# A change to a kernel

A Trainium2 kernel in raw Bass for eight cores. Each change is traced through the code before it is run; then its result is given, and at the end why.

## The inputs

From the reference program:

~~~python
D_MODEL = 1024
BATCH = 1
SEQ = 1024
DEPTH = 1
CHUNK = 64
MEM_LEN = 256
Q_BLOCK = 128
FOX_HEADS = 8
FOX_HEAD_DIM = 64
FOX_WIDTH = FOX_HEADS * FOX_HEAD_DIM
FORGET_BIAS = 2.0
SSM_GROUP = 16
SSM_WIDTH = 512
SSM_GROUPS = SSM_WIDTH // SSM_GROUP
SSM_STATE = 64
DT_MIN = 1e-3
DT_MAX = 1e-1
CA_HEADS = 8
CA_HEAD_DIM = 64
CA_WIDTH = CA_HEADS * CA_HEAD_DIM
CA_LEFT_CHUNKS = 8
CA_BAND = (CA_LEFT_CHUNKS + 1) * CHUNK
REL_MIN = -(CHUNK - 1)
REL_MAX = 4 * CHUNK
N_REL = REL_MAX - REL_MIN + 1
N_BRANCH = 3
XA_HEADS = 4
XA_HEAD_DIM = D_MODEL // XA_HEADS
D_FF = 2816
CONV_WIDTH = 3
DN_ALPHA = (2 * DEPTH) ** 0.25
DN_BETA = (8 * DEPTH) ** -0.25
LN_EPS = 1e-5
NEG_INF = -1e30
_SPLITS = (FOX_WIDTH, FOX_WIDTH, FOX_WIDTH, FOX_HEADS, SSM_WIDTH,
           CA_WIDTH, CA_WIDTH, CA_WIDTH, D_MODEL, D_MODEL, D_MODEL)
N_IN = sum(_SPLITS)
kernel_name = "hybrid_fox_s5_chunkattn_deepnorm"
~~~

The reference program's inputs, by name, type and shape, before any split over the cores:

~~~text
x: float32 [1, 1024, 1024]
mem: float32 [1, 256, 1024]
w_in: float32 [1, 1024, 6664]
b_in: float32 [1, 6664]
ssm_lambda_re: float32 [1, 32, 64]
ssm_lambda_im: float32 [1, 32, 64]
ssm_log_dt: float32 [1, 32]
ssm_b_re: float32 [1, 32, 64, 16]
ssm_b_im: float32 [1, 32, 64, 16]
ssm_c_re: float32 [1, 32, 16, 64]
ssm_c_im: float32 [1, 32, 16, 64]
ssm_d: float32 [1, 512]
ca_rel_bias: float32 [1, 8, 320]
w_fox_o: float32 [1, 512, 1024]
w_ssm_glu: float32 [1, 512, 2048]
w_ca_o: float32 [1, 512, 1024]
w_o: float32 [1, 1024, 1024]
xa_wq: float32 [1, 1024, 1024]
xa_wkv: float32 [1, 1024, 2048]
xa_wo: float32 [1, 1024, 1024]
ffn_w_up: float32 [1, 1024, 5632]
ffn_conv_w: float32 [1, 3, 2816]
ffn_conv_b: float32 [1, 2816]
ffn_w_down: float32 [1, 2816, 1024]
ln_g: float32 [1, 3, 1024]
ln_b: float32 [1, 3, 1024]
~~~

## The kernel

This version passes the check below. Parts that the changes do not touch are left out, as marked.

~~~python
from contextlib import ExitStack
import concourse.bass as bass
from concourse import mybir
F32 = mybir.dt.float32
F32R = mybir.dt.float32r
BF16 = mybir.dt.bfloat16
ALU = mybir.AluOpType
ACT = mybir.ActivationFunctionType
AXX = mybir.AxisListType.X
CORES = 8
P = 128
D = 1024
S = 1024
KD = D // P
HALF = 512
HD = 64
HEADS = 8
PAIRS = HEADS // 2
# ... lines 19 to 29 left out
MEM = 256
# ... lines 31 to 46 left out
PC = 4 * 256
STAGES = (("su", 2), ("fk", 2), ("fv", 2), ("ck", 2), ("cv", 2), ("fq", 2), ("cq", 2), ("gs", 4),
          ("glu", 4), ("gate", 8), ("foxo", 2), ("cao", 2), ("km", 4), ("wo", 4), ("vm", 3), ("xq", 4),
          ("vl", 1), ("xo", 4),
# ... lines 51 to 58 left out
PAIR_LIST = []
for _name, _count in STAGES[5:]:
    if _name in ("glu", "foxo", "cao"):
        PAIR_LIST += [(_name, j, [2 * SLOT0[_name] + j]) for j in range(2 * _count)]
    elif _name == "down":
        PAIR_LIST += [(_name, j, [2 * SLOT0[_name] + 6 * j + h for h in range(6)]) for j in range(4)]
    else:
        PAIR_LIST += [(_name, j, [2 * (SLOT0[_name] + j), 2 * (SLOT0[_name] + j) + 1])
                      for j in range(_count)]
PAIR0 = {}
for _m, (_name, _j, _) in enumerate(PAIR_LIST):
    PAIR0.setdefault(_name, _m)
PAIR_PIECE = {m: pcs for m, (_, _, pcs) in enumerate(PAIR_LIST)}
STAGE_PAIRS = {n: [m for m, (s, _, _) in enumerate(PAIR_LIST) if s == n] for n, _ in STAGES[5:]}
SLOT_END = {q // 2: m for m, pcs in PAIR_PIECE.items() for q in pcs}
def ring_place(q):
    return q % RING
EXTRA_HOMES = ((7, PAIR0["cao"]), (8, PAIR0["km"] - 1), (9, PAIR0["km"] - 1), (10, PAIR0["km"] - 1), (11, PAIR0["km"] - 1),
               (12, PAIR0["vl"]), (13, PAIR0["xo"]))
def homes():
    place, gate = {n: n % RAW_A for n in range(NA)}, {}
    free = [(-1, b) for b in range(7)] + sorted((m, b) for b, m in EXTRA_HOMES)
    for n in range(NA, N_SLOTS):
        gate[n], place[n] = free.pop(0)
        free = sorted(free + [(SLOT_END[n], place[n])])
    return place, gate
HOME, HOME_GATE = homes()
def pair_bank(m):
    name, j, _ = PAIR_LIST[m]
    if name == "vl":
        return 2
    if name in ("gs", "glu", "gate", "foxo", "cao"):
        return (2, 4, 5)[m % 3]
    if name in ("up", "down"):
        return 4 + (m - PAIR0["up"]) % 4
    return 4 + m % 2
# ... lines 95 to 100 stand in the diff
    return sum((PAIR_LIST[k][0] in ACT_EMPTIES) == act for k in range(m + 1))
X_BANK, XT_BANK, XV_BANK = (0, 1, 4, 5, 6), (7, 6), (0, 1)
CK_CHUNK = CAK // 2
BLOCKS = [(0, "u", 0, b) for b in range(NPB)] + [(f // 2, "o", f, 0) for f in range(4)]
BLOCKS += [(1, "u", 1, b) for b in range(NPB)]
OUTER = 6
OWN0, U1 = NPB, NPB + 4
SU_BLOCKS = len(BLOCKS)
for _s in range(2):
    BLOCKS += [(SLOT0["fk"] + _s, "fk", 2 * _s + f, c) for f in range(2) for c in range(2)]
for _s in range(2):
    BLOCKS += [(SLOT0["fv"] + _s, "fv", _s, b) for b in range(8)]
for _s in range(2):
    BLOCKS += [(SLOT0["ck"] + _s, "ck", 2 * _s + f, c) for f in range(2) for c in range(2)]
for _s in range(2):
    BLOCKS += [(SLOT0["cv"] + _s, "cv", _s, b) for b in range(6)]
FIRST = {}
for _j, (_s, _, _, _) in enumerate(BLOCKS):
    FIRST.setdefault(_s, _j)
N_BLOCKS = len(BLOCKS)
SPLIT_AFTER = {FIRST.get(_s + 1, N_BLOCKS) - 1: _s for _s in range(1, NA)}
SPLIT_AFTER[U1 + 2] = 0
def block_bank(j):
# ... lines 124 to 132 left out
for _t, _b in enumerate([1, 1, 2, 2, 3, 3] + [4, 4, 5, 6, 7, 8, 9, 10, 10, 11]):
# ... lines 134 to 136 left out
UNITS = [("fox", -1)] + [("fox", h) for h in range(HEADS)] + [("ca", -1)] + [("ca", h) for h in range(HEADS)]
N_UNITS = len(UNITS)
STEPS = [[0]] + [[2 * i + 1, 2 * i + 2] for i in range(PAIRS)]
STEPS += [[HEADS + 1 + u for u in step] for step in STEPS]
FIRST_FILL = STAGE_PAIRS["gs"][0]
_gs, _glu, _gate, _foxo = (STAGE_PAIRS[n] for n in ("gs", "glu", "gate", "foxo"))
# ... lines 143 to 147 left out
B_COL = {"fk": 0, "ck": 4, "fv": 8, "cv": 12, "su": 16, "fq": 20, "cq": 24, "gate": 28}
# ... lines 149 to 152 left out
HW = P // PAIRS
MB_RING = 4
def gate_tile(m):
    stage, j, _ = PAIR_LIST[m]
# ... lines 157 to 169 left out
def hybrid_layer(nc, xT, x_own, memT, w_slots, w_ff, b_ff, b_cols, su_bias, valid_u, valid_k, fox_halo_mask,
                 ca_mask, ca_halo_mask, halo_on, g_row, b_row, back_count, lam_re, lam_im, log_dt, b_re, b_im, c_re, c_im,
                 ssm_d, rel, rel_halo, conv, ln_cols, cum_scratch, out):
    with ExitStack() as ctx:
        sem = lambda name: ctx.enter_context(nc.semaphore(name))
        base, KB = 16512, 1024
        def at(name, kb, cols, dt=F32):
            return nc.alloc_sbuf_tensor_at(name, [P, cols], dt, offset=base + int(kb * KB))
        XH, XL = at("XH", 0, KD * NX, F32R), at("XL", 32.25, KD * NX, F32R)
        WH, WL = at("WH", 80.5, RING * PC, F32R), at("WL", 96.5, RING * PC, F32R)
        KTF, VF = at("KTF", 112.5, PAIRS * S), at("VF", 128.5, 8 * HALF)
        KTC, VC = at("KTC", 144.5, PAIRS * CAK), at("VC", 155.5, 6 * HALF)
# ... lines 182 to 189 left out
        UTOK = at("UTOK", 144.5625, NPB * HALF)
        WF = at("WF", 159, KD * FFC, F32R)
        MG_ = at("MAGS", 136.5, ST * P)
        R12 = at("R12", 159, 2 * ST * 2 * NPB)
        ZZ = at("ZZ", 161, 2 * ST * NPB)
        SS = at("SS", 162.5, 2 * ST * NPB)
        HT_ = at("HORNER", 164, 2 * ST * NPB)
        IDN, ONES = at("IDN", 184, P), at("ONES", 184.5, P)
        IDB, CMB = at("IDB", 185, P, BF16), at("CMB", 185.25, P, BF16)
        BC, WARM = at("BC", 185.5, 52), at("WARM", 185.71875, 1)
        CONV, LNC = at("CONV", 185.75, FF_TILES * 4), at("LNC", 186.125, 4 * KD)
        DC = at("DC", 186.375, 8)
        MX = at("MX", 186.5, 8)
        UOWN = at("UOWN", 186.5625, PAIRS * OWN)
        PRM = at("PRM", 188.625, ST * NPRM)
        SP = at("SP", 189.75, 24 * ST)
        BT, CT = at("BT", 191.25, 4 * 256), at("CT", 195.25, ST * 64)
        BP = at("BP", 199.25, 2 * 512)
        GT = at("GT", 203.25, 2 * 448)
        VK8 = at("VK8", 203.25, S)
        VROW, SUB = at("VROW", 203.25, PRIOR), at("SUB", 191.25, HALF)
        VROWR, SUBH, SUBL = at("VROWR", 161, PRIOR, F32R), at("SUBH", 193.25, HALF, F32R), at("SUBL", 164.5, HALF, F32R)
        BACKN = at("BACKN", 167, P)
# ... lines 213 to 220 stand in the diff
        SBH = at("SBH", 40.25, S)
        MBH, MBT = at("MBH", 171.625, S), at("MBT", 175.75, S)
        HT = at("HT", 48.25, 2 * P)
        GATES = at("GATES", 49.5, 24 * OWN)
        TG = at("TG", 62, 2 * 2 * OWN)
        QF, QC = at("QF", 175.75, PAIRS * OWN), at("QC", 177.8125, PAIRS * OWN)
        OF, OC = at("OF", 179.875, PAIRS * OWN), at("OC", 181.9375, PAIRS * OWN)
        XRES = at("XRES", 167.5, KD * OWN)
        QBD = {"fox": at("QBDF", 205.3125, PAIRS * HW), "ca": at("QBDC", 205.8125, PAIRS * HW)}
        CAM, CAMH = at("CAM", 188.75, CAQ), at("CAMH", 191.25, CAH)
# ... lines 231 to 236 stand in the diff
        MXX = at("MXX", 56, 4 * (XH_HEADS + 1))
        SXH, HTX = at("SXH", 41.25, MEM), at("HTX", 42.25, 2 * 8)
        QBX = at("QBX", 42.5, 64)
        XF = at("XF", 44.5, KD * OWN)
        LNT = at("LNT", 49.5, 4 * OWN)
        HP = at("HP", 112.5, FF_TILES * QN)
        CV, GL = at("CV", 62, 2 * QN), at("GL", 63, 2 * QN)
# ... lines 244 to 249 stand in the diff
        v4 = lambda t, k, c, n: t[:, :].rearrange("p (k c n) -> p k c n", k=k, c=c)
        xh, xl = v3(XH, KD, NX), v3(XL, KD, NX)
        oxp, hp = v3(OXP, KD, OWN), v3(HP, FF_TILES, QN)
        gates, tg = v3(GATES, 24, OWN), v4(TG, 2, 2, OWN)
        uown, qf, qc, of, oc = (v3(t, PAIRS, OWN) for t in (UOWN, QF, QC, OF, OC))
        rt, sq, xf, qx, mgd, xres = (v3(t, KD, OWN) for t in (RT, SQ, XF, QX, MGD, XRES))
        ktf, ktc, vf, vc = v3(KTF, PAIRS, S), v3(KTC, PAIRS, CAK), v3(VF, 8, HALF), v3(VC, 6, HALF)
        pt = v4(PT, 2, 8, OWN)
        vt = v4(VT, ST, 2, VN)
        utok = v3(UTOK, NPB, HALF)
        pair_out = lambda m, w=OWN: bank(PAIR_BANK[m])[:, 0:2 * w].rearrange("p (f n) -> p f n", f=2)
        def wh(q):
            return WH[:, ring_place(q) * PC:(ring_place(q) + 1) * PC]
        def wl(q):
            return WL[:, ring_place(q) * PC:(ring_place(q) + 1) * PC]
        def loads_before(n):
            return sum(HOME[k] == HOME[n] for k in range(1, n + 1))
        def raw_piece(q):
            return RAWS[HOME[q // 2]][:, q % 2 * PC:(q % 2 + 1) * PC]
        params, wff_loaded, sub_loaded = sem("params_loaded"), sem("ff_weights_loaded"), sem("su_bias_loaded")
        sub_hi, sub_lo = sem("su_bias_hi"), sem("su_bias_lo")
        xraw = [sem(f"x_loaded{k}") for k in range(KD)]
        x_hi, x_lo, wff_hi, wff_lo = sem("x_hi"), sem("x_lo"), sem("ff_hi"), sem("ff_lo")
        raw = [sem(f"w_loaded{b}") for b in range(len(RAWS))]
        w0_hi, w0_lo, w_hi, w_lo = sem("w_first_hi"), sem("w_first_lo"), sem("w_hi"), sem("w_lo")
        rates, ff_lo = sem("rates_loaded"), sem("forget_remainders")
        pair_done, pr_act, pr_dve = sem("pair_done"), sem("pair_emptied_by_act"), sem("pair_emptied_by_dve")
        pool_set, wff_clear, consts = sem("pool_set"), sem("ff_weights_cleared"), sem("consts_built")
        su, sa = sem("setup_dve"), sem("setup_act")
        ff_done, cum_out = sem("forget_logits_done"), sem("cum_stored")
        blk_done, blk_free = sem("block_done"), sem("block_copied")
        bt_turned, bt_copied = sem("bt_turned"), sem("bt_copied")
        mags, tt_ready, tt_turned, tj_copied = (sem("magnitudes"), sem("table_ready"), sem("table_turned"),
                                                sem("table_copied"))
        g_done, g_mult, g_used, h0 = sem("g_done"), sem("g_mult"), sem("g_used"), sem("start_state")
        bu, turned, yadd, scanned, back, h_ready, ch, y_done = (
            sem("scan_" + n) for n in ("bu", "turned", "yadd", "scanned", "back", "state", "ch", "y_done"))
        xres_loaded = sem("own_x_loaded")
        qbd_ready = sem("q_halo_ready")
        glu_sig = sem("glu_sigmoid")
        masks_in, halo_in, halo_ready, ca_ready = (sem("chunk_masks_loaded"), sem("halo_bias_loaded"),
                                                   sem("halo_bias_ready"), sem("ca_bias_ready"))
        mb_fox = [sem(f"fox_rows{b}") for b in range(MB_RING)]
        mb_ca = [sem(f"ca_bias{b}") for b in range(MB_RING)]
        halo_clear = sem("halo_bias_cleared")
        s_ready, s_sum, nmax, exp_done, rsum, p_ready = (sem("att_" + n) for n in (
            "scores", "summed", "nmax", "exp", "rsum", "p_ready"))
        t_ready, t_copied, ht_copied, pv, o_copied = (sem("att_" + n) for n in (
            "turned", "t_copied", "halo_cols", "pv", "o_copied"))
        ffs, ffa, cum_ready, b_ready = (sem("forget_logs"), sem("forget_softplus"), sem("cum_ready"),
# ... lines 300 to 305 stand in the diff
                                               "scaled", "masked")} for k in range(2)]
        ln3 = {n: sem("ln3_" + n) for n in ("params", "turned", "copied", "stats", "step", "sqrt", "ready",
                                              "normed", "scaled", "shifted")}
        xa = {n: sem("xa_" + n) for n in ("q_halo", "s", "max", "nmax", "exp", "rsum", "p", "t", "copied",
                                          "halo_cols", "pv", "out")}
        conv_step, gelu_done = sem("conv_step"), sem("gelu_done")
        out_stored = sem("out_stored")
        spv = lambda j: SP[:, ST * j:ST * j + ST]
        def last_block(n):
            return FIRST.get(n + 1, N_BLOCKS) - 1
        def split_hi(act, q):
            n, h = divmod(q, 2)
            if h == 0:
                act.wait_ge(raw[HOME[n]], 16 * loads_before(n))
                if q >= RING:
                    act.wait_ge(blk_done, last_block(n - RING // 2) + 1)
            act.activation(wh(q), raw_piece(q), ACT.Copy).then_inc(w_hi, 1)
        def split_lo(eng, q):
            eng.wait_ge(w_hi, q - 1)
            eng.tensor_tensor(wl(q), raw_piece(q), wh(q).bitcast(F32), ALU.subtract).then_inc(w_lo, 1)
        def wait_lo(eng, q):
            eng.wait_ge(w_lo, q - 1)
        wf = v3(WF, KD, FFC)
        w0_slice = lambda t, k: t(k // 4)[:, k % 4 * 256:k % 4 * 256 + 256]
        def emptied(m):
            return (pr_act if PAIR_LIST[m][0] in ACT_EMPTIES else pr_dve), emptied_count(m)
        def wait_banks(eng, m):
            if PAIR_BEFORE[m] is not None:
                eng.wait_ge(*emptied(PAIR_BEFORE[m]))
# ... lines 335 to 340 stand in the diff
            dst = pair_out(m)
            nk = x.shape[1]
            wait_banks(pe, m)
            wait_loaded(pe, m)
            for f in range(2):
                for k in range(nk):
                    if ready and f == 0 and k % 4 == 0:
                        pe.wait_ge(*ready(k // 4))
                    w = raw_piece(PAIR_PIECE[m][k // 4])
                    c0 = k % 4 * 256 + f * P
                    mm = pe.matmul(dst[:, f, :], w[:, c0:c0 + P], x[:, k, :], start=(k == 0), stop=(k == nk - 1))
            mm.then_inc(pair_done, 1)
        def pe_su_bias(pe, j):
            _, _, a, b = BLOCKS[j]
            for part in (SUBH, SUBL):
                mm = pe.matmul(bank(block_bank(j))[:, 0:256], VROWR[32:33, P * b:P * b + P],
                               part[32:33, 256 * a:256 * a + 256], start=False, stop=(part is SUBL))
            mm.then_inc(blk_done, 1)
        def pe_first(pe):
            pe.wait_ge(wff_lo, 1)
            for k in range(KD):
                pe.wait_ge(x_lo, k + 1)
                for x_ in (xh, xl):
# ... lines 364 to 378 left out
        def pe_own(pe, j):
            s, _, a, _ = BLOCKS[j]
            if j == OWN0 + 2:
                pe.wait_ge(raw[HOME[1]], 16)
            pe.wait_ge(blk_free, bank_before(j) + 1)
            for k in range(KD):
                w = raw_piece(2 * s + k // 4)
# ... lines 386 to 389 left out
        def pe_block(pe, j):
# ... lines 391 to 395 left out
            dst = bank(block_bank(j))
            for k in range(KD):
                q, kk = 2 * s + k // 4, k % 4
                if kind in ("u", "fv", "cv"):
                    p0 = {"u": P * b, "fv": K0 + P * b, "cv": CA0 + (64 + P * (b - 1) if b else 0)}[kind]
                    w = slice(kk * 256, kk * 256 + 256)
                    for x_, w_ in ((xh, wh), (xh, wl), (xl, wh)):
                        mm = pe.matmul(dst[:, 0:256], x_[:, k, p0:p0 + P], w_(q)[:, w],
                                       start=(k == 0 and x_ is xh and w_ is wh),
                                       stop=(k == KD - 1 and x_ is xl and kind != "u"))
                else:
                    p0, n = {"fk": (K0 + HALF * b, HALF),
                             "ck": (CA0 + CK_CHUNK * b, CK_CHUNK)}[kind]
                    w = slice(kk * 256 + a % 2 * P, kk * 256 + a % 2 * P + P)
                    for i, (w_, x_) in enumerate(((wh, xh), (wh, xl), (wl, xh))):
                        mm = pe.matmul(dst[:, 0:n], w_(q)[:, w], x_[:, k, p0:p0 + n],
# ... lines 412 to 416 left out
        def act_block(act, j):
# ... lines 418 to 420 left out
            if kind in ("u", "fv", "cv"):
                dst = {"u": utok, "fv": vf, "cv": vc}[kind][:, b, 256 * a:256 * a + 256]
                act.activation(dst, src[:, 0:256], ACT.Copy).then_inc(blk_free, 1)
            else:
                dst, n, scale, col = {"o": (uown[:, a, :], OWN, 1.0, "su"),
# ... lines 426 to 429 left out
                act.activation(dst, src[:, 0:n], ACT.Identity, bias=BC[:, c:c + 1],
# ... lines 431 to 456 left out
        def pe_scan_in(pe, k):
            i, tau = divmod(k, 4)
            r = slice(32 * tau, 32 * tau + 32)
# ... lines 460 to 516 left out
        def pool_scan(pool, k):
            if k < ST:
# ... lines 519 to 524 left out
                pool.tensor_tensor(YG[:, g + OWN:g + 2 * OWN], t4(3), t4(2), ALU.subtract).then_inc(yadd, 1)
            if k:
# ... lines 527 to 532 left out
                pool.tensor_tensor(HH[:, h:h + OWN], p4(0), p4(1), ALU.subtract)
                pool.tensor_tensor(HH[:, h + OWN:h + 2 * OWN], p4(2), p4(3), ALU.add).then_inc(h_ready, 1)
        head_index = lambda u: u - 1 if UNITS[u][0] == "fox" else u - 2
        unit_of_head = lambda v: v + 1 if v < HEADS else v + 2
        score_col = lambda u: 0 if UNITS[u][1] < 0 or UNITS[u][1] % 2 == 0 else 6 * HALF
        turn_bank = lambda u, g: bank(score_col(u) // HALF + g)
        def halo_rows(t, r):
            q, e = divmod(r, 2)
            return t[HEADS * q + e:HEADS * q + HEADS:2, :]
        def prob_tile(u):
            return SBH[:, :] if UNITS[u][1] < 0 else SB[:, head_index(u) % 2 * S:(head_index(u) % 2 + 1) * S]
        def pe_scores(pe, step):
            units = STEPS[step]
# ... lines 546 to 548 left out
            if step:
                pe.wait_ge(t_copied, 2 * units[0])
            if step == 1:
                pe.wait_ge(y_done, PAIRS)
            if h < 0:
                pe.wait_ge(qbd_ready, 1 if kind == "fox" else 2)
                for c in range(0, n, HALF):
                    w = min(HALF, n - c)
                    for p in range(PAIRS):
                        g = slice(HW * p, HW * p + HW)
# ... lines 559 to 563 left out
            for c in range(0, n, HALF):
                w = min(HALF, n - c)
                last = c + w == n
                for u in units:
                    r = slice(HD * (UNITS[u][1] % 2), HD * (UNITS[u][1] % 2) + HD)
# ... lines 569 to 577 left out
        def pe_turn(pe, u, g):
# ... lines 579 to 581 left out
            for i, (col, _) in enumerate(turns(u)[g]):
                mm = pe.transpose(turn_bank(u, g)[:, i * P:(i + 1) * P], src[:, col:col + P], IDN[:, :])
            mm.then_inc(t_ready, 1)
        def act_turn(act, u, g):
# ... lines 586 to 590 left out
            if h < 0:
                c0 = (0 if kind == "fox" else P) + 16 * b0
                act.activation(HT[:, c0:c0 + 16 * n].rearrange("p (b g r) -> p b g r", g=PAIRS, r=4),
                               src.rearrange("p b (g r) -> p b g r", r=HW)[:, :, :, 0:4],
                               ACT.Copy).then_inc(t_copied, 1)
            else:
                i = head_index(u) // 2
                if i and g == 0:
                    act.wait_ge(pv, 2 * i)
                act.activation(pt[:, h % 2, b0:b0 + n, HALO:OWN], src, ACT.Copy).then_inc(t_copied, 1)
        def pool_halo_cols(pool, i):
            fox = i < PAIRS
            pool.wait_ge(t_copied, 2 if fox else 2 * (HEADS + 2))
            if i:
                pool.wait_ge(pv, 2 * i)
            c0, n, b0 = (0, 8, 0) if fox else (P, 4, 1)
            src = HT[:, c0 + 16 * b0:c0 + 16 * (b0 + n)].rearrange("p (b g q e) -> p g e b q", g=PAIRS, q=HALO, e=2)
            pool.tensor_copy(pt[:, :, 0:n, 0:HALO], src[:, i % PAIRS]).then_inc(ht_copied, 1)
        def pe_values(pe, step):
            units = STEPS[step]
# ... lines 611 to 618 left out
            first = HT[0:64, P:P + 16].rearrange("p (g q e) -> p g q e", g=PAIRS, q=HALO)
            for b in range(8 if kind == "fox" else 6):
                for u in units:
                    h = UNITS[u][1]
                    hh = h % 2
                    rows, cols = slice(HD * hh, HD * hh + HD), slice(HD * h, HD * h + HD)
# ... lines 625 to 641 left out
                    if last:
                        mm.then_inc(pv, 1)
        def act_values(act, step):
            units = STEPS[step]
# ... lines 646 to 649 left out
            act.wait_ge(pv, 2 * i + 2)
            dst, c = (of, B_COL["fv"] + p) if kind == "fox" else (oc, B_COL["cv"] + p)
            act.activation(dst[:, p, :], bank(3)[:, 0:OWN], ACT.Identity,
                           bias=BC[:, c:c + 1]).then_inc(o_copied, 1)
        def dve_rowmax(dve, u):
# ... lines 655 to 659 left out
            else:
# ... lines 661 to 663 left out
                else:
                    dve.wait_ge(ca_ready, v - HEADS + 1)
# ... lines 666 to 686 left out
        def pe_sums(pe, dst, src, w, ready, done):
            pe.wait_ge(*ready)
            for k in range(KD):
                mm = pe.matmul(dst[:, 0:w], ONES[:, :], src[:, k, :], start=(k == 0), stop=(k == KD - 1))
            mm.then_inc(done, 1)
        halves_of = lambda h: slice(4 * h, 4 * h + 4)
# ... lines 693 to 702 left out
        def dve_ln_begin(dve, which, x, w):
            ln = lns[which]
            dve.wait_ge(ln["mean"], 1)
            for h in range(2):
                dve.tensor_tensor(x[:, halves_of(h), :], x[:, halves_of(h), :],
                                  bank(0)[:, 0:w].unsqueeze(1).to_broadcast([P, 4, w]),
                                  ALU.subtract).then_inc(ln["centred"], 1)
# ... lines 710 to 752 left out
        def dve_ln_mask(dve):
            ln = lns[1]
            for h in range(2):
                ks = halves_of(h)
                dve.wait_ge(*((ln["scaled"], 4) if h else (ln["scaled0"], 1)))
                dve.tensor_scalar(xf[:, ks, 0:HALO], xf[:, ks, 0:HALO], DC[:, 6:7], None,
                                  ALU.mult).then_inc(ln["masked"], 1)
        ptx = v4(PTX, 2, 2, OWN)
        km, vm = v3(KM, KD, MEM), v3(VM, 2, D)
        x_rows = lambda u: slice(0, 2 * XH_HEADS) if u == 0 else slice(0, P)
        x_prob = lambda u: SXH[:, :] if u == 0 else SX[:, (u - 1) * MEM:u * MEM]
        x_col = lambda r, j, u: MXX[r, j * (XH_HEADS + 1) + u:j * (XH_HEADS + 1) + u + 1]
        def pe_x_scores(pe, u):
# ... lines 766 to 768 left out
            for c in chunks:
                q = QBX[:, 8 * c:8 * c + 8] if u == 0 else qx[:, c, HALO:OWN]
                mm = pe.matmul(bank(X_BANK[u])[x_rows(u), 0:MEM], q, km[:, c, :], start=(c == chunks[0]),
                               stop=(c == chunks[-1]))
            mm.then_inc(xa["s"], 1)
        def dve_x_max(dve, u):
            r = x_rows(u)
            dve.wait_ge(xa["s"], u + 1)
            dve.reduce_max(x_col(r, 0, u), bank(X_BANK[u])[r, 0:MEM], AXX).then_inc(xa["max"], 1)
            dve.wait_ge(xa["max"], u + 1)
            dve.tensor_scalar(x_col(r, 1, u), x_col(r, 0, u), -1.0, None, ALU.mult).then_inc(xa["nmax"], 1)
        def act_x_exp(act, u):
            r = x_rows(u)
            act.wait_ge(xa["nmax"], u + 1)
            act.activation(x_prob(u)[r, :], bank(X_BANK[u])[r, 0:MEM], ACT.Exp, bias=x_col(r, 1, u),
# ... lines 784 to 800 left out
        def act_x_turn(act, u):
            src = bank(XT_BANK[u % 2])[:, 0:2 * P].rearrange("p (b q) -> p b q", q=P)
            act.wait_ge(xa["t"], u + 1)
            if u == 0:
                act.activation(HTX[:, :].rearrange("p (b q) -> p b q", b=2), src[:, :, 0:2 * XH_HEADS],
                               ACT.Copy).then_inc(xa["copied"], 1)
            else:
                if u >= 3:
                    act.wait_ge(xa["pv"], u - 2)
                act.activation(ptx[:, (u - 1) % 2, :, HALO:OWN], src, ACT.Copy).then_inc(xa["copied"], 1)
        x_out = lambda h: bank(XV_BANK[h % 2]).rearrange("p (c n) -> p c n", c=2)[:, :, 0:OWN]
        def pe_x_values(pe, h):
# ... lines 813 to 816 left out
            if h == XH_HEADS - 1:
                pe.wait_ge(*emptied(PAIR0["vl"]))
            for c2 in range(2):
                f0 = (2 * h + c2) * P
                for c in range(2):
                    mm = pe.matmul(x_out(h)[:, c2, :], vm[:, c, f0:f0 + P], ptx[:, h % 2, c, :],
                                   start=(c == 0), stop=(c == 1))
            mm.then_inc(xa["pv"], 1)
        def act_x_values(act, h):
            act.wait_ge(xa["pv"], h + 1)
            act.activation(oxp[:, 2 * h:2 * h + 2, :], x_out(h), ACT.Copy).then_inc(xa["out"], 1)
# ... lines 828 to 835 left out
        def act_residual(act):
            for h in range(2):
                act.wait_ge(ln3["turned"], h + 1)
                act.activation(XFT[:, h * HALF:(h + 1) * HALF], bank(2 + h), ACT.Copy).then_inc(ln3["copied"], 1)
        def pe_down(pe, m):
            wait_banks(pe, m)
            wait_loaded(pe, m)
            dst = bank(PAIR_BANK[m])[:, 0:256]
            for k in range(FF_TILES):
                pe.wait_ge(*emptied(STAGE_PAIRS["up"][k]))
                w = raw_piece(PAIR_PIECE[m][k // 4])
                mm = pe.matmul(dst, hp[:, k, :], w[:, k % 4 * 256:(k % 4 + 1) * 256], start=(k == 0),
                               stop=(k == FF_TILES - 1))
            mm.then_inc(pair_done, 1)
        def dve_down(dve, m):
            j = m - PAIR0["down"]
# ... lines 852 to 858 left out
        def dve_rows(dve, chain):
            dve.wait_ge(ln3["stats"], 4)
            chain(dve.bn_aggr(STATS[:, 24:26], STATS[:, 0:24]))
            dve.tensor_scalar(stat(2), stat(1), LN_EPS, None, ALU.add).then_inc(ln3["step"], 1)
# ... lines 863 to 874 left out
        def act_rows(act):
            act.wait_ge(ln3["step"], 1)
# ... lines 877 to 889 left out
        def _(sp_):
            def load(n):
# ... lines 892 to 899 left out
                elif HOME_GATE[n] >= 0:
                    sp_.wait_ge(pair_done, HOME_GATE[n] + 1)
                elif HOME[n] < RAW_A:
                    for h in range(2):
                        wait_lo(sp_, 2 * (NA - RAW_A + HOME[n]) + h)
                elif HOME[n] < 4:
# ... lines 906 to 908 left out
                sp_.dma_start(RAWS[HOME[n]][:, :], w_slots[n]).then_inc(raw[HOME[n]], 16)
            for k in range(KD):
                sp_.dma_start(XRAW[:, k * NX:(k + 1) * NX], xT[k]).then_inc(xraw[k], 16)
                c0 = k * 256
                sp_.dma_start(RAWS[HOME[0]][:, c0:c0 + 256], w_slots[0][:, c0:c0 + 256]).then_inc(xraw[k], 16)
# ... lines 914 to 921 left out
        def _(pool):
# ... lines 923 to 943 left out
            for dst, src in small:
                pool.dma_start(dst, src).then_inc(params, 16)
            pool.wait_ge(cum_ready, 1)
            pool.dma_start(cum_scratch, FFE[0:8, :]).then_inc(cum_out, 16)
            for k in range(ST + 1):
# ... lines 949 to 952 left out
                if k == MBH_TILES:
# ... lines 954 to 956 left out
                    for r in range(4):
                        pool.dma_start(MBH[r:P:HW, :], cum_scratch[r % 2:HEADS:2, :]).then_inc(halo_in, 16)
# ... lines 959 to 965 left out
            pool.wait_ge(y_done, PAIRS)
# ... lines 967 to 974 left out
            def rows(v):
# ... lines 976 to 978 left out
                if v < HEADS:
                    pool.dma_start(MB[b][:, :], cum_scratch[v:v + 1, :].partition_broadcast(P)).then_inc(mb_fox[b], 16)
                else:
                    pool.dma_start(MB[b][:, 0:CAQ], rel[v - HEADS]).then_inc(mb_ca[b], 16)
            def mask_rows(v):
                b = v % MB_RING
                pool.wait_ge(masks_in, 80)
                pool.wait_ge(mb_ca[b], 16 * ((v - HEADS) // MB_RING + 1))
# ... lines 987 to 989 left out
            for i in range(HEADS):
                pool_halo_cols(pool, i)
                for v in range(2 * i + MB_RING, min(2 * i + MB_RING + 2, 2 * HEADS)):
# ... lines 993 to 997 left out
                elif i == 1:
# ... lines 999 to 1001 left out
                    pool.dma_start(MRAW[:, :].rearrange("p (k t) -> p k t", k=KD),
                                   memT.rearrange("k p t -> p k t")).then_inc(mem_loaded, 16)
                for v in range(2 * i + 2, 2 * i + 4):
                    if HEADS <= v < 2 * HEADS:
                        mask_rows(v)
            pool.wait_ge(pv, 2 * HEADS)
# ... lines 1008 to 1011 left out
            pool.wait_ge(*emptied(PAIR0["xq"] + 3))
# ... lines 1013 to 1015 left out
            for h in range(XH_HEADS):
                pool.wait_ge(xa["copied"], 1)
                if h >= 2:
                    pool.wait_ge(xa["pv"], h - 1)
# ... lines 1020 to 1022 left out
            for dst, src in ((GROW, g_row), (BROW, b_row)):
                pool.dma_start(dst[:, :], src.partition_broadcast(P)).then_inc(ln3["params"], 16)
# ... lines 1025 to 1027 left out
        def _(act):
            act.dma_start(WFF[:, :], w_ff).then_inc(wff_loaded, 16)
            for dst, src in ((SP[:, 0:16], lam_re), (SP[:, 16:32], lam_im), (SP[:, 32:48], log_dt)):
                act.dma_start(dst, src).then_inc(rates, 16)
# ... lines 1032 to 1035 left out
            act.activation(wf[:, :, 0:8], v3(WFF, KD, 8), ACT.Copy).then_inc(wff_hi, 1)
            for k in range(KD):
                act.wait_ge(xraw[k], 32)
                act.activation(xh[:, k, :], XRAW[:, k * NX:(k + 1) * NX], ACT.Copy).then_inc(x_hi, 1)
                act.activation(w0_slice(wh, k), w0_slice(raw_piece, k), ACT.Copy).then_inc(w0_hi, 1)
# ... lines 1041 to 1052 left out
            act.activation(SUBH[32:33, :], SUB[32:33, :], ACT.Copy).then_inc(sub_hi, 1)
            act.activation(VROWR[32:33, :], VROW[32:33, :], ACT.Copy).then_inc(sub_hi, 1)
# ... lines 1055 to 1069 left out
            def copy_bt():
                for c in range(2):
                    act.wait_ge(bt_turned, c + 1)
                    act.activation(BT[:, c * HALF:(c + 1) * HALF], bank(6 + c), ACT.Copy).then_inc(bt_copied, 1)
            def copy_table(n):
                g = TABLE_GROUPS - 1 - n
                act.wait_ge(tt_turned, n + 1)
                act.activation(TJ[:, g * HALF:(g + 1) * HALF], bank(4 + n % 4), ACT.Copy).then_inc(tj_copied, 1)
# ... lines 1078 to 1089 left out
            act.wait_ge(y_done, PAIRS)
            act.activation(UOWN[:, :], UOWN[:, :], ACT.Gelu_apprx_tanh).then_inc(y_act, 1)
            def after_pair(m):
                stage, j, _ = PAIR_LIST[m]
                two = slice(2 * j, 2 * j + 2)
# ... lines 1095 to 1097 left out
                ps = pair_out(m, 256 if stage in ("km", "vm", "vl") else OWN)
# ... lines 1099 to 1113 left out
                    if j >= 2:
                        act.wait_ge(*emptied(m - 2))
                    act.activation(tg[:, j % 2, 0, :], ps[:, 1, :], ACT.Tanh, scale=0.5).then_inc(glu_sig, 1)
                elif stage == "km":
                    act.activation(km[:, two, :], ps, ACT.Copy, scale=0.0625).then_inc(pr_act, 1)
                elif stage == "xq":
                    act.activation(qx[:, two, :], ps, ACT.Copy).then_inc(pr_act, 1)
                else:
                    c = j + (len(STAGE_PAIRS["vm"]) if stage == "vl" else 0)
                    act.activation(vm[:, :, c * 256:(c + 1) * 256], ps, ACT.Copy).then_inc(pr_act, 1)
            for m in STAGE_PAIRS["fq"] + STAGE_PAIRS["cq"]:
                after_pair(m)
            act_exp(act, 0)
            after_pair(FIRST_FILL)
            for step, (before, behind) in enumerate(FILL):
                for u in STEPS[step]:
                    act_turn(act, u, 0)
                    act_turn(act, u, 1)
                for m in before:
                    after_pair(m)
                if step + 1 < len(STEPS):
                    for u in STEPS[step + 1]:
                        act_exp(act, u)
# ... lines 1137 to 1146 stand in the diff
                    act_ln_sqrt(act, 0, OWN)
                    act_ln_scale(act, 0, rt, xf, OWN)
            for m in STAGE_PAIRS["xq"]:
                after_pair(m)
            for u in range(XH_HEADS + 1):
                act_x_exp(act, u)
            for u in range(XH_HEADS + 1):
                act_x_turn(act, u)
                if u >= 2:
                    act_x_values(act, u - 2)
                if u == 2:
                    after_pair(PAIR0["vl"])
            act_x_values(act, XH_HEADS - 1)
            act_ln_begin(act, 1, rt, sq, OWN)
            act_ln_sqrt(act, 1, OWN)
            act_ln_scale(act, 1, rt, xf, OWN)
            for i, m in enumerate(STAGE_PAIRS["up"]):
                if i == 2:
                    act_residual(act)
                act.wait_ge(conv_step, 4 * i + 4)
                act.activation(GL[:, i % 2 * QN:(i % 2 + 1) * QN], CV[:, i % 2 * QN:(i % 2 + 1) * QN],
                               ACT.Gelu_apprx_tanh).then_inc(gelu_done, 1)
            act.activation(WARM[:, :], DC[:, 5:6], ACT.Sqrt)
            act_rows(act)
        @block.tensor
        def _(pe):
# ... lines 1173 to 1208 left out
            for m in STAGE_PAIRS["fq"] + STAGE_PAIRS["cq"]:
                pe_pair(pe, m, xres)
            def filler(m):
                stage = PAIR_LIST[m][0]
                if stage == "glu":
                    pe.wait_ge(y_act, 1)
                    pe_pair(pe, m, uown)
                elif stage == "foxo":
                    pe.wait_ge(o_copied, PAIRS)
                    pe_pair(pe, m, of)
                elif stage == "cao":
                    pe.wait_ge(o_copied, 2 * PAIRS)
                    pe_pair(pe, m, oc)
                else:
                    pe_pair(pe, m, xres)
            pe.wait_ge(blk_free, N_BLOCKS)
            pe_scores(pe, 0)
            filler(FIRST_FILL)
            pe.wait_ge(*emptied(PAIR0["cq"] + 1))
            for step, (before, behind) in enumerate(FILL):
                for u in STEPS[step]:
                    pe_turn(pe, u, 0)
                    pe_turn(pe, u, 1)
                for m in before:
                    filler(m)
                if step + 1 < len(STEPS):
                    pe_scores(pe, step + 1)
                pe_values(pe, step)
                for m in behind:
# ... lines 1238 to 1256 stand in the diff
                pe_pair(pe, m, mgd, lambda i: (merged, 2 * i + 2))
            for j, m in enumerate(STAGE_PAIRS["vm"]):
                memory_pair(m)
                if j == 0:
                    pe_sums(pe, bank(0), rt, OWN, emptied(PAIR0["wo"] + 3), lns[0]["mean"])
                elif j == 1:
                    pe_variance(pe, 0, sq, OWN)
            for m in STAGE_PAIRS["xq"]:
                pe_pair(pe, m, xf, lambda i: (lns[0]["scaled"], 4) if i else (lns[0]["scaled0"], 1))
            pe.wait_ge(*emptied(PAIR0["xq"] + 3))
            for u in range(XH_HEADS + 1):
                pe_x_scores(pe, u)
            memory_pair(PAIR0["vl"])
            for u in range(XH_HEADS + 1):
                pe_x_turn(pe, u)
                if u >= 2:
                    pe_x_values(pe, u - 2)
            pe_x_values(pe, XH_HEADS - 1)
            pe.wait_ge(xa["out"], XH_HEADS)
            for m in STAGE_PAIRS["xo"]:
                pe_pair(pe, m, oxp)
            pe_ln(pe, 1, rt, sq, OWN, emptied(PAIR0["xo"] + 3))
            for i, m in enumerate(STAGE_PAIRS["up"]):
# ... lines 1280 to 1282 left out
            for m in STAGE_PAIRS["down"]:
                pe_down(pe, m)
        @block.vector
        def _(dve):
# ... lines 1287 to 1301 left out
            TT(wf[:, :, 32:40], v3(WFF, KD, 8), wf[:, :, 0:8].bitcast(F32), ALU.subtract).then_inc(wff_lo, 1)
# ... lines 1303 to 1336 left out
            def doubled(m):
# ... lines 1338 to 1340 left out
                TT(E(0, m), v(16), v(17), ALU.subtract)
                link(STT(E(1, m), c, 2.0, s, ALU.mult, ALU.mult))
                unit(E(0, m), E(1, m))
            for k in range(KD):
                dve.wait_ge(x_hi, k + 1)
                TT(xl[:, k, :], XRAW[:, k * NX:(k + 1) * NX], xh[:, k, :].bitcast(F32),
                   ALU.subtract).then_inc(x_lo, 1)
                dve.wait_ge(w0_hi, k + 1)
                TT(w0_slice(wl, k), w0_slice(raw_piece, k), w0_slice(wh, k).bitcast(F32),
                   ALU.subtract).then_inc(w0_lo, 1)
# ... lines 1351 to 1361 left out
            TT(SUBL[32:33, :], SUB[32:33, :], SUBH[32:33, :].bitcast(F32), ALU.subtract).then_inc(sub_lo, 1)
# ... lines 1363 to 1393 left out
            link(TT(v(16), v(16), v(17), ALU.subtract))
# ... lines 1395 to 1399 left out
            for c, (x1, x2, op) in enumerate(((br, bi, ALU.subtract), (bi, br, ALU.add))):
                TT(t3(BTMP[:, 0:256]), x2, gb(20), ALU.mult)
                link(TT(t3(BBAR[:, c * 256:(c + 1) * 256]), x1, gb(19), ALU.mult))
                for g in range(2):
                    r = slice(64 * g, 64 * g + 64)
# ... lines 1405 to 1411 left out
            def phases():
                dve.memset(vt[:, :, 0, 0:1], 1.0)
                link(dve.memset(vt[:, :, 1, 0:1], 0.0))
                for m in range(8):
# ... lines 1416 to 1421 left out
                    link(TT(vt[:, :, 0, n0:n0 + n], tmp(0), tmp(1), ALU.subtract))
# ... lines 1423 to 1425 left out
            def table_rows():
                dve.wait_ge(mags, 1)
                table, magnitude = v4(TT_, ST, 2, P), v3(MG_, ST, P)
                TT(table[:, :, 0, :], magnitude, vt[:, :, 0, 0:P], ALU.mult)
                TT(table[:, :, 1, :], magnitude, vt[:, :, 1, 0:P], ALU.mult).then_inc(tt_ready, 1)
            def forget_sums():
                link(TS(FFB[0:8, :], FFB[0:8, :], 0.0, None, ALU.min))
                dve.wait_ge(ffa, 2)
                link(TT(FFB[0:8, :], FFB[0:8, :], FFE[0:8, :], ALU.subtract))
                link(dve.tensor_tensor_scan(FFE[0:8, :], DC[0:8, 5:6].to_broadcast([8, S]),
                                            FFB[0:8, :], 0.0, ALU.mult, ALU.subtract))
                TT(FFE[0:8, :], FFE[0:8, :], VK8[0:8, :], ALU.add).then_inc(cum_ready, 1)
            def start_state():
# ... lines 1439 to 1446 left out
                link(TT(z(1), r(1, 0), r(0, 1), ALU.subtract))
                TT(tmp(0), z(0), last(0), ALU.mult)
                link(TT(tmp(1), z(1), last(1), ALU.mult))
                link(TT(s(0), tmp(0), tmp(1), ALU.subtract))
# ... lines 1451 to 1456 left out
                for n in range(1, NPB):
# ... lines 1458 to 1461 left out
                    TT(v(9), v(9), v(10), ALU.subtract)
# ... lines 1463 to 1486 left out
            def after_pair(m):
                stage, j, _ = PAIR_LIST[m]
                two = slice(2 * j, 2 * j + 2)
# ... lines 1490 to 1496 left out
                if stage == "glu":
                    g, t = gates[:, 8 + j, :], tg[:, j % 2, 0, :]
                    dve.wait_ge(glu_sig, j + 1)
                    if j == 0:
                        dve.wait_ge(*emptied(STAGE_PAIRS["gs"][-1]))
# ... lines 1502 to 1504 left out
                elif stage == "foxo":
                    g = gates[:, two, :]
                    if j == 0:
                        dve.wait_ge(*emptied(STAGE_PAIRS["gate"][-1]))
# ... lines 1509 to 1511 left out
                elif stage == "cao":
# ... lines 1513 to 1516 left out
                elif stage == "wo":
                    STT(rt[:, two, :], xres[:, two, :], DOUBLED * ALPHA, ps, ALU.mult, ALU.add).then_inc(pr_dve, 1)
                else:
                    STT(rt[:, two, :], xf[:, two, :], ALPHA, ps, ALU.mult, ALU.add).then_inc(pr_dve, 1)
            def halo_queries(kind, q):
                dve.wait_ge(*emptied(PAIR0["fq" if kind == "fox" else "cq"] + 1))
                for h in range(HEADS):
                    p, hh = divmod(h, 2)
                    r = slice(HD * hh, HD * hh + HD)
                    cp = dve.tensor_copy(QBD[kind][r, HW * p + hh:HW * p + hh + 3:2], q[r, p, 0:HALO])
                cp.then_inc(qbd_ready, 1)
            dve.wait_ge(pool_set, 2)
            for kind, q in (("fox", qf), ("ca", qc)):
                halo_queries(kind, q)
            dve_rowmax(dve, 0)
            dve_normalise(dve, 0)
            after_pair(FIRST_FILL)
            for step, (before, behind) in enumerate(FILL):
                for m in before:
                    after_pair(m)
                if step + 1 < len(STEPS):
                    for u in STEPS[step + 1]:
                        dve_rowmax(dve, u)
                    for u in STEPS[step + 1]:
# ... lines 1541 to 1554 stand in the diff
                after_pair(m)
            for u in range(XH_HEADS + 1):
                dve_x_max(dve, u)
            for u in range(XH_HEADS + 1):
                dve_x_normalise(dve, u)
            for m in STAGE_PAIRS["xo"]:
                after_pair(m)
            dve_ln_begin(dve, 1, rt, OWN)
            dve_ln_end(dve, 1, rt, xf, OWN, chain)
            dve_ln_mask(dve)
            for i, m in enumerate(STAGE_PAIRS["up"]):
                ps = pair_out(m)
                cv = CV[:, i % 2 * QN:(i % 2 + 1) * QN]
                tap = lambda n: CONV[:, 4 * i + n:4 * i + n + 1]
                wait_pair(dve, m)
                for n in range(3):
                    x_ = ps[:, 0, 2 - n:2 - n + QN]
                    if n == 0:
                        ins = TS(cv, x_, tap(2), tap(3), ALU.mult, ALU.add)
                    else:
                        ins = STT(cv, x_, tap(2 - n), cv, ALU.mult, ALU.add)
                    ins.then_inc(conv_step, 1 if n < 2 else 2)
                    if n < 2:
                        dve.wait_ge(conv_step, 4 * i + n + 1)
                dve.wait_ge(gelu_done, i + 1)
                TT(hp[:, i, :], GL[:, i % 2 * QN:(i % 2 + 1) * QN], ps[:, 1, HALO:OWN], ALU.mult).then_inc(pr_dve, 1)
            for m in STAGE_PAIRS["down"]:
                after_pair(m)
            dve_rows(dve, chain)
def kernel(**inputs):
# ... lines 1585 to 1593 left out
    def piece(w, k, c):
# ... lines 1595 to 1597 left out
        return full.reshape(4, P, 256).transpose(1, 0, 2).reshape(P, PC)
# ... lines 1599 to 1601 left out
    mats = {"foxo": g["w_fox_o"][0], "cao": g["w_ca_o"][0], "wo": g["w_o"][0], "km": kv[:, :D], "vm": kv[:, D:], "vl": kv[:, D + 3 * 256:],
            "xq": g["xa_wq"][0], "xo": g["xa_wo"][0], **{n: w for n, (w, _) in part.items()}}
    pieces = []
    for name, count in STAGES:
# ... lines 1606 to 1610 left out
        elif name in ("foxo", "cao"):
# ... lines 1612 to 1618 left out
    w_slots = np.stack(pieces).reshape(N_SLOTS, 2, P, PC).transpose(0, 2, 1, 3).reshape(N_SLOTS, P, 2 * PC)
# ... lines 1620 to 1624 left out
    halo_pos = np.repeat(np.arange(PRIOR, PRIOR + HALO), HEADS)
    ca_keys, halo_keys = np.arange(NX - CAQ, NX), np.arange(CA0, CA0 + CAH)
    shared = {
        "memT": g["mem"][0].T.reshape(KD, P, MEM), "w_slots": w_slots,
# ... lines 1629 to 1647 left out
    for c in range(CORES):
# ... lines 1649 to 1655 left out
        arrays = {
            **shared, "xT": window.reshape(KD, P, NX), "x_own": window[:, PRIOR:].reshape(KD, P, OWN),
            "valid_u": (token[:PRIOR] >= 0).astype(f32).reshape(1, -1),
            "valid_k": np.tile(hide(token[K0:] >= 0), (HEADS, 1)),
# ... lines 1660 to 1672 left out
~~~

## The check

Each version is built for the chip and then run in the instruction-level simulator with its race detector on. The run must end, and the outputs must be finite and agree with the reference within bounds. A version can fail by a data race, a semaphore race, a deadlock, NaN or inf, wrong values, a read of memory that it has not written, or a refusal by the build. The simulator fills memory that was never written with NaN and refuses most reads of bytes that still belong to an earlier tile.

## Change 1, to the kernel above

~~~diff
--- before.py
+++ after.py
@@ -95,6 +95,10 @@
 PAIR_BANK = [pair_bank(m) for m in range(len(PAIR_LIST))]
 PAIR_BEFORE = [max((k for k in range(m) if PAIR_BANK[k] == PAIR_BANK[m]), default=None)
                for m in range(len(PAIR_LIST))]
+RAW_KB = (64.5, 72.5, 80.5, 96.5, 88.5, 104.5, 0, 8, 175.75, 189, 133.5, 141.5, 197, 16)
+MEM_PAIRS = STAGE_PAIRS["km"] + STAGE_PAIRS["vm"] + STAGE_PAIRS["vl"]
+MEM_SLOT = {m: PAIR_PIECE[m][0] // 2 for m in MEM_PAIRS}
+MEM_SPLIT_STEP = PAIRS + 1
 ACT_EMPTIES = ("fq", "cq", "gs", "gate", "km", "vm", "vl", "xq")
 def emptied_count(m):
     act = PAIR_LIST[m][0] in ACT_EMPTIES
@@ -213,8 +217,7 @@
         WFF = at("WFF", 207.25, 64)
         T4, YG = at("T4", 199.25, 4 * OWN), at("YG", 201.3125, 4 * OWN)
         P4, HH = at("P4", 203.375, 4 * OWN), at("HH", 205.4375, 4 * OWN)
-        RAWS = [at(f"RAW{b}", kb, 2048) for b, kb in enumerate(
-            (64.5, 72.5, 80.5, 96.5, 88.5, 104.5, 0, 8, 175.75, 189, 133.5, 141.5, 197, 16))]
+        RAWS = [at(f"RAW{b}", kb, 2048) for b, kb in enumerate(RAW_KB)]
         SB = at("SB", 16, 2 * S)
         MB = [at(f"MB{b}", kb, S) for b, kb in enumerate((24, 28, 8, 12))]
         PT = at("PT", 32, 2 * 8 * OWN)
@@ -231,6 +234,8 @@
         MGD = at("MGD", 112.5, KD * OWN)
         RT, SQ = at("RT", 125, KD * OWN), at("SQ", 129.25, KD * OWN)
         MRAW = at("MRAW", 197, KD * MEM)
+        MH, ML = at("MH", 116.75, KD * MEM, F32R), at("ML", 197, KD * MEM, F32R)
+        WKH = [at("WKH0", 149.5, 2048, F32R), at("WKH1", 32, 2048, F32R)]
         KM, VM = at("KM", 157.5, KD * MEM), at("VM", 16, 2 * D)
         QX, OXP = at("QX", 24.25, KD * OWN), at("OXP", 28.5, KD * OWN)
         SX, PTX = at("SX", 57, XH_HEADS * MEM), at("PTX", 39, 2 * 2 * OWN)
@@ -244,6 +249,7 @@
         YT, XFT = at("YT", 149.5, D), at("XFT", 153.5, D)
         GROW, BROW = at("GROW", 157.5, D), at("BROW", 161.5, D)
         STATS = at("STATS", 56.25, 4 * 6 + 8)
+        WKL = {HOME[n]: at(f"WKL{n}", RAW_KB[HOME[n]], 2048, F32R) for n in MEM_SLOT.values()}
         PS = ctx.enter_context(nc.psum_tensor("PS", [P, 8 * HALF], F32))
         bank = lambda b: PS[:, b * HALF:(b + 1) * HALF]
         v3 = lambda t, k, n: t[:, :].rearrange("p (k n) -> p k n", k=k)
@@ -300,6 +306,7 @@
                                         sem("b_matrices"))
         y_act = sem("ssm_gelu")
         merged, mem_loaded = sem("merged"), sem("mem_loaded")
+        mem_hi, mem_lo, wk_hi, wk_lo = sem("mem_hi"), sem("mem_lo"), sem("kv_weights_hi"), sem("kv_weights_lo")
         dv = sem("dve_chain")
         lns = [{n: sem(f"ln{k}_{n}") for n in ("mean", "centred", "squared", "var", "veps", "sqrt", "rstd",
                                                "normed0", "normed", "scaled0",
@@ -335,6 +342,34 @@
         def wait_loaded(pe, m):
             for n in sorted({q // 2 for q in PAIR_PIECE[m]}):
                 pe.wait_ge(raw[HOME[n]], 16 * loads_before(n))
+        def act_mem_split(act):
+            act.wait_ge(mem_loaded, 16)
+            act.wait_ge(pv, HEADS)
+            for h in range(2):
+                c = slice(h * 4 * MEM, (h + 1) * 4 * MEM)
+                act.activation(MH[:, c], MRAW[:, c], ACT.Copy).then_inc(mem_hi, 1)
+        def dve_mem_split(dve):
+            for h in range(2):
+                c = slice(h * 4 * MEM, (h + 1) * 4 * MEM)
+                dve.wait_ge(mem_hi, h + 1)
+                dve.tensor_tensor(ML[:, c], MRAW[:, c], MH[:, c].bitcast(F32), ALU.subtract).then_inc(mem_lo, 1)
+        def act_kv_split(act, i):
+            n = MEM_SLOT[MEM_PAIRS[i]]
+            act.wait_ge(raw[HOME[n]], 16 * loads_before(n))
+            if i >= 2:
+                act.wait_ge(pair_done, MEM_PAIRS[i - 2] + 1)
+            else:
+                act.wait_ge(pv, 2 * HEADS)
+            for h in range(2):
+                c = slice(h * PC, (h + 1) * PC)
+                act.activation(WKH[i % 2][:, c], RAWS[HOME[n]][:, c], ACT.Copy).then_inc(wk_hi, 1)
+        def dve_kv_split(dve, i):
+            n = MEM_SLOT[MEM_PAIRS[i]]
+            for h in range(2):
+                c = slice(h * PC, (h + 1) * PC)
+                dve.wait_ge(wk_hi, 2 * i + h + 1)
+                dve.tensor_tensor(WKL[HOME[n]][:, c], RAWS[HOME[n]][:, c], WKH[i % 2][:, c].bitcast(F32),
+                                  ALU.subtract).then_inc(wk_lo, 1)
         def wait_pair(eng, m):
             eng.wait_ge(pair_done, m + 1)
         def pe_pair(pe, m, x, ready=None):
@@ -1137,10 +1172,17 @@
                 act_values(act, step)
                 for m in behind:
                     after_pair(m)
-            for m in STAGE_PAIRS["cao"] + STAGE_PAIRS["km"] + STAGE_PAIRS["wo"]:
+                if step == MEM_SPLIT_STEP:
+                    act_mem_split(act)
+            act_kv_split(act, 0)
+            act_kv_split(act, 1)
+            for i, m in enumerate(STAGE_PAIRS["km"]):
                 after_pair(m)
+                act_kv_split(act, i + 2)
             for j, m in enumerate(STAGE_PAIRS["vm"]):
                 after_pair(m)
+                if j < 2:
+                    act_kv_split(act, j + 6)
                 if j == 0:
                     act_ln_begin(act, 0, rt, sq, OWN)
                 elif j == 1:
@@ -1238,19 +1280,24 @@
                     filler(m)
             for m in STAGE_PAIRS["cao"]:
                 filler(m)
-            mraw = v3(MRAW, KD, MEM)
+            mh, ml = v3(MH, KD, MEM), v3(ML, KD, MEM)
             def memory_pair(m):
                 dst = pair_out(m, 256)
+                i = MEM_PAIRS.index(m)
+                whi, wlo = WKH[i % 2], WKL[HOME[MEM_SLOT[m]]]
                 wait_banks(pe, m)
-                wait_loaded(pe, m)
                 for f in range(2):
+                    fs = slice(f * P, (f + 1) * P)
                     for k in range(KD):
-                        w = raw_piece(PAIR_PIECE[m][k // 4])[:, k % 4 * 256:(k % 4 + 1) * 256]
-                        fs = slice(f * P, (f + 1) * P)
-                        a, b = (w[:, fs], mraw[:, k, :]) if PAIR_LIST[m][0] == "km" else (mraw[:, k, fs], w)
-                        mm = pe.matmul(dst[:, f, :], a, b, start=(k == 0), stop=(k == KD - 1))
+                        if f == 0 and k % 4 == 0:
+                            pe.wait_ge(wk_lo, 2 * i + k // 4 + 1)
+                        ks = slice(k * 256, (k + 1) * 256)
+                        for t, (w, x) in enumerate(((whi, mh), (whi, ml), (wlo, mh))):
+                            a, b = ((w[:, ks][:, fs], x[:, k, :]) if PAIR_LIST[m][0] == "km"
+                                    else (x[:, k, fs], w[:, ks]))
+                            mm = pe.matmul(dst[:, f, :], a, b, start=(k == 0 and t == 0), stop=(k == KD - 1 and t == 2))
                 mm.then_inc(pair_done, 1)
-            pe.wait_ge(mem_loaded, 16)
+            pe.wait_ge(mem_lo, 2)
             for m in STAGE_PAIRS["km"]:
                 memory_pair(m)
             for m in STAGE_PAIRS["wo"]:
@@ -1541,14 +1588,22 @@
                         dve_normalise(dve, u)
                 for m in behind:
                     after_pair(m)
+                if step == MEM_SPLIT_STEP:
+                    dve_mem_split(dve)
             for m in STAGE_PAIRS["cao"]:
                 after_pair(m)
-            for m in STAGE_PAIRS["km"] + STAGE_PAIRS["wo"]:
+                if m - PAIR0["cao"] in (0, 2):
+                    dve_kv_split(dve, (m - PAIR0["cao"]) // 2)
+            for i in range(2, 6):
+                dve_kv_split(dve, i)
+            for m in STAGE_PAIRS["wo"]:
                 after_pair(m)
             for j, m in enumerate(STAGE_PAIRS["vm"]):
                 after_pair(m)
                 if j == 0:
                     dve_ln_begin(dve, 0, rt, OWN)
+                if j < 2:
+                    dve_kv_split(dve, j + 6)
                 elif j == 1:
                     dve_ln_end(dve, 0, rt, xf, OWN, chain)
             for m in STAGE_PAIRS["xq"]:
~~~

### Trace

1. The diff, hunk by hunk.
- Constants: the home offsets become `RAW_KB`; new `MEM_PAIRS` (km 4, vm 3, vl 1, so 8 entries), `MEM_SLOT`, `MEM_SPLIT_STEP` = 5.
- Buffers: `MH` at 116.75 (8 KiB), `ML` at 197 over `MRAW`, `WKH` at 149.5 and 32 (8 KiB each), `WKL` over the raw homes.
- Semaphores: `mem_hi`, `mem_lo`, `wk_hi`, `wk_lo`.
- Four split helpers, two on ACT and two on DVE.
- ACT main program: the memory split after step 5; kv splits 0, 1, then i+2 in the km loop, then j+6 in the vm loop. The calls for cao and wo go.
- PE: `memory_pair` makes three products per k from the split operands, waiting on `wk_lo` and `mem_lo`.
- DVE main program: the memory split after step 5, kv splits 0 and 1 among the cao pairs, 2 to 5 before wo, and j+6 in the vm loop beside the layer-norm calls.

2. `MH` covers 116.75 to 124.75. `KTF` covers 112.5 to 128.5. Could fox scores still read it? `act.wait_ge(pv, HEADS)` is pv >= 8, reached by the last fox values. PE issues the fox scores before those values, and the Trainium skill's TensorE page says MATMULs start and complete in program order. `MGD` holds 8*130*4 = 4160 bytes, ending near 116.57; `RT` starts at 125. Both miss `MH`. Closed.

3. `ML` is written over `MRAW` in place. ACT reads half h and increments `mem_hi`; DVE waits `mem_hi, h + 1` before it overwrites the same half, element for element. ACT first waits `mem_loaded, 16`, so the DMA has landed. Home 12 is also at 197, with gate `(12, PAIR0["vl"])`, so its next load follows the last reader of `ML`. Closed.

4. `WKH0`, 149.5 to 157.5, covers parts of `KTC` and `VC`. Splits 0 and 1 wait `pv, 2 * HEADS` = 16, the last chunk values, after all chunk scores. `KM` starts at 157.5. `WKH1`, 32 to 40, covers `PT`, whose last readers are those same values. Closed for the first writes.

5. `WKH1` overlaps `PTX` (39 to about 41.03) and `OXP` (28.5 to about 32.57). Its last use is i = 7, vl. PE issues `memory_pair(PAIR0["vl"])` before any `pe_x_turn`. ACT writes `PTX` only after `xa["t"]`, Pool after `xa["copied"]` >= 1, and ACT writes `OXP` after `xa["pv"]`. All three follow the vl matmuls in PE order. Closed.

6. Reuse of the two `WKH` tiles: ACT split i >= 2 waits `pair_done, MEM_PAIRS[i - 2] + 1`. Split 2 waits for km0, split 4 for km2, split 6 for vm0, split 7 for vm1. DVE also reads `WKH[i % 2]`; could that read be late? PE pair i-2 had waited for `wk_lo` up to 2*(i-2)+2, so DVE is done with it. Closed.

7. Counts. ACT makes splits 0, 1, 2..5, 6, 7: 16 increments of `wk_hi`. DVE makes the same eight: `wk_lo` ends at 16. PE waits for 1 and 2 at i = 0, 9 and 10 at i = 4, and 15 and 16 at i = 7. They agree. DVE's write over the raw home follows ACT's read by `wk_hi`, and ACT waited for the load; PE therefore needs no `wait_loaded`.

8. Could the new order block before wo? DVE does splits 2 to 5 before it empties wo. Split 5 needs ACT's split 5, which follows `after_pair(km3)` and needs `pair_done` of km3. PE runs km0 to km3 before wo, and the km banks are emptied by ACT. No cycle appears among these waits. The full table of home gates depends on constants left out, so the load times cannot be formed exactly.

9. New matmul operands: both are F32R in every product, on SBUF, with 256 moving columns at most. Starts are `k == 0 and t == 0`, once for each f. The f = 1 start clears only bits in the bank while f = 0 is complete, and nothing is added to f = 0 afterwards. Closed.

10. The ACT vm loop: `if j < 2: act_kv_split(act, j + 6)` stands before `if j == 0: act_ln_begin` and `elif j == 1:`. The elif still belongs to `if j == 0`. At j = 1 ACT does split 7, then `act_ln_sqrt` and `act_ln_scale`. Unbroken.

11. The DVE vm loop, with its new lines in order: `if j == 0: dve_ln_begin(...)`, then `if j < 2: dve_kv_split(dve, j + 6)`, then `elif j == 1: dve_ln_end(dve, 0, rt, xf, OWN, chain)`. To which if does the elif belong now? To `if j < 2`.
- j = 0: ln_begin, split 6; the elif is skipped.
- j = 1: `j < 2` is true, split 7; the elif is skipped.
- j = 2: `j < 2` is false and `j == 1` is false; nothing.
So `dve_ln_end` for layer norm 0 is never emitted. The only other printed call is `dve_ln_end(dve, 1, ...)`, on the other set of semaphores.

12. What waits for it? After its kv work ACT calls `act_ln_sqrt(act, 0, OWN)` and `act_ln_scale(act, 0, rt, xf, OWN)`. Their bodies are left out, but the set `lns[0]` has "veps", "rstd", "normed0" and "normed", which are among the steps between variance and scale. PE's xq pairs wait `(lns[0]["scaled0"], 1)` and then `(lns[0]["scaled"], 4)`, the results of the scaling of the normed rows. With the DVE half absent, ACT stands at its layer-norm wait, PE at xq pair 0, and DVE goes on to `dve_x_max(dve, 0)`, whose `xa["s"]` comes only from PE after xq. SP waits behind `pair_done`.

13. Weighing. The memory aliases and split counts close by printed waits. The riskiest of them, `WKH1` against `PTX`, closes by PE order. The lost `dve_ln_end` holds on every schedule and comes before any output. If the left-out ACT bodies did not wait for DVE, a stale or raced layer norm would result instead, which is unlikely given the semaphores named. The forecast is a hang: ACT, PE and DVE wait for ever around layer norm 0.

Verdict before the run: it deadlocks (chance of passing: 2 in 100).

### Result

The version deadlocked.

~~~text
DeadlockException: Deadlock detected!
simulate(): machine quiescent with 75 timeline(s) still parked — deadlock:
  core 0 I-1208: parked on SemWait { wait: SyncWait { sync_type: semaphore, id: 210, ant_name: Some("ln0_veps"), wait_mode: sem_ge_imm, wait_value: Some(1), wait_reg: None }, receive_overhead_ns: 8 }
  core 0 I-318: parked on SemWait { wait: SyncWait { sync_type: semaphore, id: 137, ant_name: Some("pair_done"), wait_mode: sem_ge_imm, wait_value: Some(44), wait_reg: None }, receive_overhead_ns: 0 }
[cut]
~~~

## Trying a fix

Steps 11 and 12 found this: `ln0_veps` >= 1 is never reached because `dve_ln_end` for norm 0 is skipped. `pair_done` >= 44 needs xq pair 43, behind that norm. The list is cut. A repair needs `j == 1` tested separately; the ACT loop is intact.

~~~diff
--- before.py
+++ after.py
@@ -1605,5 +1605,5 @@
                 if j < 2:
                     dve_kv_split(dve, j + 6)
-                elif j == 1:
+                if j == 1:
                     dve_ln_end(dve, 0, rt, xf, OWN, chain)
             for m in STAGE_PAIRS["xq"]:
~~~

At `j == 1` the Vector engine now does split 7 and then `dve_ln_end`, matching ACT, which does split 7 before `act_ln_sqrt`. Split 7 needs only vm1 and the vl load, both before xq, so no new cycle appears. No split count or buffer changes. What remains is a fault that the hang hid, in xq, the vl pair or the reuse of `WKH1`; the trace closes that reuse by PE order, so the risk is small. Chance of passing: 90 in 100.

The patched version passed the check.

The run confirms that norm 0 completes once `j == 1` is tested by itself and the check finds no second fault; the patched version was not run on a chip. The patch cures the fault, gives up no part of the change and adds no wait that the kernel lacked before the change. The forecast's "Split 7 needs only vm1 and the vl load" is too narrow: ACT issues `act_ln_begin(act, 0, rt, sq, OWN)` before split 7. The attempt's "A repair needs `j == 1` tested separately" is too strict: moving the two `if j < 2:` lines below the `if j == 0:` / `elif j == 1:` chain would also restore the call, though that version was not run.

## Why change 1 failed

By Python's rule an `elif` belongs to the nearest `if` chain above it, and the inserted `if j < 2:` started a new chain. Before the change, `if j == 0:` and `elif j == 1:` stood directly together, so index 1 still reached the second half of the norm. A chip would hang as well: the missing increment is absent from the program itself, and the Trainium skill's page on debugging hangs lists unsatisfiable semaphore waits as a cause.

The trace in hindsight. The forecast was right. Step 11 decided it by running the chain for j = 0, 1 and 2, and step 12 carried it to ACT and PE. Step 12 rested on the left-out bodies of `act_ln_sqrt`, `act_ln_scale` and `dve_ln_end`; the message shows that something does wait for `veps`, likely `act_ln_sqrt`, so the outcome was a hang and not the stale norm that step 13 allowed for. Step 12 also placed DVE at `dve_x_max(dve, 0)`, but DVE first calls `after_pair` for the xq pairs, and the start of that helper is left out, so the printed text does not show at which of the two it stops. Step 8 left the home gates open; the patched version leaves them unchanged and runs to the end, which settles that doubt in the simulator only. The pass is consistent with what steps 2 to 7 and 9 closed.

To carry over. When a statement is inserted into a loop with an if/elif chain, check which `if` each later `elif` now belongs to, and run every loop index to see that each call in the chain is still emitted.
